# A change to a kernel

A Trainium2 kernel in raw Bass. Each change is traced through the code before it is run; then its result is given, and at the end why.

## The inputs

From the reference program:

~~~python
D_MODEL = 1024
BATCH = 1
SEQ = 512
DEPTH = 2
CHUNK = 64
N_META = 16
PAD_FRONT = 128 - N_META
Q_BLOCK = 128
NORM_EPS = 1e-6
NEG_INF = -1e30
A_HEADS = 8
A_DIM = 64
IDX_HEADS = 8
IDX_DIM = 64
IDX_SCALE = (IDX_DIM ** -0.5) * (IDX_HEADS ** -0.5)
TOPK_MAX = 256
B_HEADS = 4
B_DK = 64
B_DV = 128
GLA_GATE_RANK = 16
GLA_TAU = 16.0
C_HEADS = 4
C_DK = 64
C_DV = 128
ROPE_BASE = 10000.0
D_HEADS = 8
D_DIM = 64
REL_BUCKETS = 32
REL_MAX_DIST = 128
SPLIT_AB = (A_HEADS * A_DIM, A_HEADS * A_DIM, A_HEADS * A_DIM, A_HEADS * A_DIM,
            IDX_HEADS * IDX_DIM, IDX_DIM, IDX_HEADS,
            B_HEADS * B_DK, B_HEADS * B_DK, B_HEADS * B_DV, B_HEADS * B_DV, GLA_GATE_RANK)
SPLIT_CD = (C_HEADS * C_DK, C_HEADS * C_DK, C_HEADS * C_DV, C_HEADS * C_DV,
            D_HEADS * D_DIM, D_HEADS * D_DIM, D_HEADS * D_DIM, D_HEADS * D_DIM)
W_AB = sum(SPLIT_AB)
W_CD = sum(SPLIT_CD)
MIX_AB = A_HEADS * A_DIM + B_HEADS * B_DV
N_EVEN = (DEPTH + 1) // 2
def setup_inputs(seed=0):
    out = dict(first_inputs(seed))
    for name, value in second_inputs(seed + 1).items():
        if name != "x":
            out[name + "_2"] = value
    return out
def setup_inputs(seed=0):
    import zlib
    import numpy as np
    out = dict(_drawn_inputs(seed))
    spreads = {}
    factors = {'rel_bias': 6.849,
     'a_q_a_norm_2': 8.0,
     'a_kv_a_norm_2': 6.006,
     'a_q_head_norm_2': 8.0,
     'a_k_head_norm_2': 8.0,
     'ffn2_norm_2': 8.0,
     'a_pool_scale_2': 7.666}
    for name, (base, spread) in spreads.items():
        noise = np.random.default_rng([zlib.crc32(name.encode()), seed]).standard_normal(out[name].shape)
        drawn = base * np.exp(spread * noise) if base else spread * noise
        out[name] = __import__('jax').numpy.asarray(drawn.astype(out[name].dtype))
    for name, factor in factors.items():
        out[name] = (out[name] * factor).astype(out[name].dtype)
    return out
~~~

## The kernel

This version passes the check below. Parts that the changes do not touch are left out, as marked.

~~~python
import numpy as np
import concourse.bass as bass
from concourse import mybir
from contextlib import ExitStack
F32 = mybir.dt.float32
F32R = mybir.dt.float32r
BF16 = mybir.dt.bfloat16
ALU = mybir.AluOpType
ACT = mybir.ActivationFunctionType
AX = mybir.AxisListType
P = 128
D = 1024
KT = D // P
SEQ = 512
META = 16
T = SEQ + META
# ... lines 17 to 30 left out
LH = 4
# ... lines 32 to 45 left out
def shape_constants():
# ... lines 47 to 63 left out
    lg = np.log(1.0 - 2.0 ** (-5.0 - np.arange(LH)))
    out["decay"] = np.concatenate([np.where(same, np.exp(lg[h] * np.maximum(c - s, 0)), 0.0) for h in range(LH)], 1)
    out["chunk_tri"] = np.concatenate([same * 1.0] * 2, 1)
    i = np.arange(CH)
    out["xi"] = np.concatenate([np.exp(lg[2 * q + p // HD][:, None] * (i + 1)[None, :]) for q in range(2)], 1)
    out["zeta"] = np.stack([np.exp(lg[h] * (CH - 1 - p % CH)) for h in range(LH)], 1)
    out["zeta_meta"] = np.stack([np.exp(lg[h] * (META - 1 - np.minimum(p, META - 1))) for h in range(LH)], 1)
    out["chunk_decay"] = np.stack([np.exp(lg[2 * q + p // HD] * CH) for q in range(2)], 1)
    out["suffix"] = -1.0 * (s >= c)
    out["minus_one"] = -np.ones((P, P))
# ... lines 74 to 82 left out
    cd = ("decay", "xi", "zeta", "zeta_meta", "chunk_decay", "suffix", "not_before")
# ... lines 84 to 86 left out
    for n, a in out.items():
        i = 1 if n in cd else 2 if n in mla else 3 if n in turn else 0
# ... lines 89 to 116 left out
def weight_plan():
# ... lines 118 to 176 left out
    for q in range(D // BC):
        for part, ev in ((1, "DD"), (2, "DD"), (0, "DD")):
            blocks.append(Block(("c_w_in_2", 0), (0, D), [(part * D + q * BC, BC, 0)], ev))
# ... lines 180 to 213 left out
def program(nc, inp, const_in, buckets_in, out, bias_line):
    ctx = ExitStack()
    sems = {}
    def S(name):
        if name not in sems:
            sems[name] = ctx.enter_context(nc.semaphore(name))
        return sems[name]
    ps = ctx.enter_context(nc.psum_tensor("ps", [P, 8, 512], F32))
# ... lines 222 to 228 left out
    XA, XB = 16512, 20736
    K = [at("K0", 24960, [P, CONST_DATA[0].shape[1]]), None, None, None]
    gain = at("gain", 25600, [P, NROWS + 8])
    rstd = at("rstd", 25720, [P, T])
    tmp = at("tmp", 26248, [P, 2, T])
    rtok = at("rtok", 27304, [P, NT + 1])
    minus_r0 = at("minus_r0", 25472, [P, P], F32R)
    sum_high, sum_low = at("sum_high", 26248, [P, T], F32R), at("sum_low", 26776, [P, T], F32R)
    both_high, both_low = at("both_high", 28016, [P, SEQ], F32R), at("both_low", 28528, [P, SEQ], F32R)
    S0, GA, GB = 27312, 44760, 48984
    def const(name, c0=0, n=None, rows=P):
        pack, at_, width = CONST[name]
        return K[pack][0:rows, at_ + c0:at_ + (width if n is None else c0 + n)]
    ident = const("ident")
# ... lines 243 to 251 left out
    agT = at("agT", 34096, [P, 4, T])
# ... lines 253 to 282 left out
    weighed = at("weighed", XA, [P, 512])
    factors = at("factors", XA + 512, [P, 512])
    bm = at("bm", 17536, [P, 2, T])
    mx = at("mx", 37552, [P, 2 + 2 * HEADS, 1])
    lg = at("lg", 41840, [P, 2, T])
    pt_first = at("pt_first", 42896, [P, 2, 5 * P])
    pt = at("pt", XB, [P, 4, 5 * P])
# ... lines 290 to 372 left out
    xcols = slice(META, T)
    order = ["ab", "cd", "ffn0", "mla", "qlat", "kvlat", "ffn1", "ffn2", "conv", "ffn3"]
    LATE = ["ab", "cd", "ffn0", "mla", "ffn1", "ffn2", "conv", "ffn3"]
    LATE_GAIN = {"ab": ROW_AT["norm_g"], "cd": ROW_AT["norm_g"] + 8, "ffn0": NROWS, "mla": ROW_AT["mix_norm_2"], "ffn1": ROW_AT["ffn2_norm_2"],
# ... lines 377 to 382 left out
    tiles_before, roots_before = {}, {}
    tiles = roots = 0
    for i_, name in enumerate(order):
        tiles_before[name], roots_before[name] = (i_, tiles), roots
        tiles += {"qlat": 3, "kvlat": 2}.get(name, KT)
        roots += 2 if name == "ffn0" else 1
# ... lines 389 to 404 left out
        for c0, n, to in blk.cols:
# ... lines 406 to 409 left out
        c0, n, to = blk.cols[-1]
# ... lines 411 to 421 left out
    def seven_both(name, k):
# ... lines 423 to 426 left out
        return tparts[T_ORDER.index(name)][:, k, :, :].rearrange("p a c -> p (a c)")
    def seven_high_part(name, k):
        return seven_both(name, k)[:, 0, :] if name[0] == "B" else tparts[T_ORDER.index(name)][:, k, 0, :]
# ... lines 430 to 433 left out
    def seven_sums_dve(dve, b):
        n = SEVENS.index(b)
# ... lines 436 to 439 left out
    def seven_high(act, b):
        n = SEVENS.index(b)
# ... lines 442 to 456 left out
    def seven_pe(pe, b, f, first):
        u, n = BLOCKS[b].unit0, SEVENS.index(b)
        for j, (left, right) in enumerate(zip(LEFT, RIGHT)):
# ... lines 460 to 462 left out
            elif left in ("S2", "S4", "S3"):
                pe.wait_ge(S("gate_copy"), 3 * n + ("S2", "S4", "S3").index(left) + 1)
            elif left == "A22":
                pe.wait_ge(S("gate_mid"), n + 1)
            if first and right[0] == "T":
                pe.wait_ge(S("formed_low"), 4 * f + T_ORDER.index(right) + 1)
# ... lines 469 to 478 left out
    def seven_copy(act, b):
        n = SEVENS.index(b)
# ... lines 481 to 483 left out
    def seven_dve(dve, b, r):
        n, u = SEVENS.index(b), BLOCKS[b].unit0
        a, z = slice(0, QN), slice(QN, SEQ)
# ... lines 487 to 512 left out
    def formed_sums_dve(dve, f, names):
        b = lambda row, col: bf[:, QT * row - QT:QT * row, QN * col - QN:QN * col]
        t = lambda name: tsum[T_ORDER.index(name)][:, :, :]
        sums = {"T1": (b(1, 2), b(1, 1), 1), "T3": (b(2, 2), b(1, 2), 1), "T2": (b(2, 2), t("T1"), 1), "T4": (b(2, 1), t("T2"), 3)}
        for name in names:
            p0, p1, after = sums[name]
# ... lines 519 to 543 left out
    def split_first_high(act, h):
        ks = slice(4 * h, 4 * h + 4)
        act.wait_ge(S("raw_ready_0" if h else "raw_first"), 16)
        nc.scalar.activation(wh[:, 0, ks, :], raw[:, 0, ks, :], ACT.Copy).then_inc(S("weights_high" if h else "first_high"), 1)
    def split_low(pool, b):
# ... lines 549 to 555 left out
        for k0 in range(0, k, 2):
            if b == 0 and k0 % 4 == 0:
                pool.wait_ge(S("weights_high" if k0 else "first_high"), 1)
            ks = slice(k0, min(k, k0 + 2))
# ... lines 560 to 602 left out
                if h:
                    last.then_inc(S("unit_done"), 1)
    def unit_steps(pe, units, hi, lo):
        for b, i in units:
            wait_slot(pe, BLOCKS[b].unit0 + i)
            for k in range(BLOCKS[b].kts):
                if i == 0 and k % 2 == 0:
# ... lines 610 to 616 stand in the diff
            wait_slot(pe, blk.unit0 + i)
            for k in range(blk.kts):
                if i == 0 and k % 2 == 0:
                    pe.wait_ge(S("weights_low"), low_count(b, k))
# ... lines 621 to 627 stand in the diff
               "ffn2": evacs_before(FIRST["ffn2"], "D") - KT, "conv": evacs_before(FIRST["conv_in"], "D") - KT,
               "ffn3": evacs_before(FIRST["conv_out"], "D")}
    def late_src(name, m):
        return H[:, m, :] if name in ("ab", "cd") else H[:, m, META:T]
    def late_pair(name, m):
        return (NH1[:, m, :], NL1[:, m, :]) if name in ("ab", "cd") else (NH2[:, m, :], NL2[:, m, :])
    def late_square_at(name, m):
        return tmp[:, m % 2, 0:T] if name in ("ab", "cd") else ps[:, 6 + m % 2, :]
    def late_high(act, name, m):
        g = gain[:, LATE_GAIN[name] + m:LATE_GAIN[name] + m + 1]
        if name == "ab":
# ... lines 639 to 644 left out
    def late_square(act, name, m):
        if m >= 2:
            act.wait_ge(S("square_added"), tiles_before[name][1] + m - 1)
        if name == "ffn0":
# ... lines 649 to 651 left out
    def late_pair_act(act, name, q, b):
        late_high(act, name, 2 * q)
        if q:
            late_square(act, name, 2 * q - 1)
        if q < KT // 2 - 1:
            split_high(act, b)
            late_high(act, name, 2 * q + 1)
            late_square(act, name, 2 * q)
        else:
            late_high(act, name, KT - 1)
# ... lines 662 to 668 stand in the diff
        dve.wait_ge(S("norm_high"), tiles_before[name][1] + m + 1)
        nc.vector.scalar_tensor_tensor(out=lo, in0=late_src(name, m), scalar=g, in1=hi.bitcast(F32), op0=ALU.mult,
                                       op1=ALU.subtract).then_inc(S("norm_low"), 1)
    def late_add(dve, name, m):
        w = T if name in ("ab", "cd") else SEQ
        n = tiles_before[name][1] + m
        dve.wait_ge(S("square"), n + 1)
        if m:
            dve.wait_ge(S("square_added"), n)
            if name == "ffn0":
                nc.vector.tensor_tensor(both[:, :], ps[:, 4 + m % 2, :], both[:, :], ALU.add)
            ins = nc.vector.tensor_tensor(rstd[:, 0:w], late_square_at(name, m), rstd[:, 0:w], ALU.add)
            if name == "ffn0" and m == KT - 1:
                step(dve, ins)
                ins = nc.vector.scalar_tensor_tensor(out=both[:, :], in0=rstd[:, 0:SEQ], scalar=EPS, in1=both[:, :], op0=ALU.mult, op1=ALU.add)
            ins.then_inc(S("square_added"), 1)
        else:
            if name == "ffn0":
                nc.vector.tensor_copy(both[:, :], ps[:, 4, :])
            nc.vector.tensor_copy(rstd[:, 0:w], late_square_at(name, 0)).then_inc(S("square_added"), 1)
    def late_parts_act(act, name):
        w = T if name in ("ab", "cd") else SEQ
        act.wait_ge(S("square_added"), tiles_before[name][1] + KT)
        nc.scalar.activation(sum_high[:, 0:w], rstd[:, 0:w], ACT.Copy).then_inc(S("sum_high"), 1)
        if name == "ffn0":
            nc.scalar.activation(both_high[:, :], both[:, :], ACT.Copy).then_inc(S("sum_high"), 1)
# ... lines 695 to 711 stand in the diff
                nc.tensor.matmul(ps[0:n, 4, 300 + t:301 + t], rstd[:, c0:c0 + n], const("minus_one", 0, 1), start=True, stop=True)
            for h in range(2):
                for x, part in enumerate((sum_high, sum_low)):
                    last = nc.tensor.matmul(ps[:, 4 + h, 0:T // 2], minus_r0[:, :], part[:, h * (T // 2):(h + 1) * (T // 2)], start=x == 0, stop=x == 1)
        else:
            if name == "ffn0":
                for x, part in enumerate((both_high, both_low)):
                    nc.tensor.matmul(ps[:, 5, :], minus_r0[:, :], part[:, :], start=x == 0, stop=x == 1)
            for x, part in enumerate((sum_high, sum_low)):
                last = nc.tensor.matmul(ps[:, 4, :], minus_r0[:, :], part[:, 0:SEQ], start=x == 0, stop=x == 1)
        last.then_inc(S("norm_summed"), 1)
    def late_root_act(act, name):
        i = tiles_before[name][0]
        act.wait_ge(S("norm_summed"), i + 1)
        if name in ("ab", "cd"):
            nc.scalar.activation(rtok[0:META, 0:1], ps[0:META, 4, 300:301], ACT.Sqrt, scale=-1.0 / D, bias=EPS)
            nc.scalar.activation(rtok[:, 1:NT + 1], ps[:, 4, 301:301 + NT], ACT.Sqrt, scale=-1.0 / D, bias=EPS)
            ins = nc.scalar.activation(halves(rstd[:, :], T), banks(4, T), ACT.Sqrt, scale=-1.0 / D, bias=EPS)
        else:
            if name == "ffn0":
                nc.scalar.activation(both[:, :], ps[:, 5, :], ACT.Sqrt, scale=-1.0 / D, bias=EPS * EPS).then_inc(S("norm_root"), 1)
            ins = nc.scalar.activation(rstd[:, 0:SEQ], ps[:, 4, :], ACT.Sqrt, scale=-1.0 / D, bias=EPS)
        ins.then_inc(S("norm_root"), 1)
    def late_scale_dve(dve, name):
        i = tiles_before[name][0]
        dve.wait_ge(S("norm_root"), roots_before[name] + 1)
        if name in ("ab", "cd"):
            nc.vector.reciprocal(rtok[0:META, 0:1], rtok[0:META, 0:1])
            nc.vector.reciprocal(rtok[:, 1:NT + 1], rtok[:, 1:NT + 1]).then_inc(S("parts_ready"), 1)
        w = T if name in ("ab", "cd") else SEQ
        if name == "ffn0":
            step(dve, nc.vector.reciprocal(both[:, :], both[:, :]))
            return
        step(dve, nc.vector.reciprocal(rstd[:, 0:w], rstd[:, 0:w]))
    def final_gain_dve(dve, m):
        step(dve, nc.vector.scalar_tensor_tensor(out=H[:, m, META:T], in0=H[:, m, META:T], scalar=gain[:, ROW_AT["final_g"] + m:ROW_AT["final_g"] + m + 1],
                                                 in1=rstd[:, 0:SEQ], op0=ALU.mult, op1=ALU.mult))
    def late_ready(pe, name):
        n = tiles_before[name][1]
# ... lines 751 to 757 left out
    def lat_act(act, m):
        n = tiles_before["qlat"][1] + m
        act.wait_ge(S("evac_dve"), UNITS[BLOCKS[FIRST["mla_in"]].unit0 + LAT_UNIT[m]][1])
        nc.scalar.activation(lath[:, m, :], lat_src(m), ACT.Copy, scale=lat_gain(m)).then_inc(S("norm_high"), 1)
        if m >= 2:
            act.wait_ge(S("square_added"), n - 1)
        nc.scalar.activation(tmp[:, m % 2, 0:SEQ], lat_src(m), ACT.Square).then_inc(S("square"), 1)
    def lat_dve(dve, m):
        n = tiles_before["qlat"][1] + m
# ... lines 767 to 771 left out
        if m in (0, 3):
            nc.vector.tensor_copy(acc, tmp[:, m % 2, 0:SEQ]).then_inc(S("square_added"), 1)
        else:
            dve.wait_ge(S("square_added"), n)
            nc.vector.tensor_tensor(acc, acc, tmp[:, m % 2, 0:SEQ], ALU.add).then_inc(S("square_added"), 1)
    def lat_sum_pe(pe):
        pe.wait_ge(S("square_added"), tiles_before["kvlat"][1] + 2)
        for which in range(2):
            for t in range(NT):
                last = nc.tensor.matmul(ps[:, 4, which * NT + t:which * NT + t + 1], lat_squares[:, which, t * P:(t + 1) * P], const("minus_one", 0, 1),
                                        start=True, stop=True)
            last.then_inc(S("norm_summed"), 1)
    def lat_root_act(act):
        act.wait_ge(S("norm_summed"), tiles_before["kvlat"][0] + 1)
# ... lines 786 to 791 left out
    def lat_ready(pe, m0):
        n = tiles_before["qlat"][1] + m0
# ... lines 794 to 798 left out
    def step(eng, ins):
        key = "dve_step" if eng is dve_e[0] else "act_step" if eng is act_e[0] else "pool_step"
        chain[key] = chain.get(key, 0) + 1
# ... lines 802 to 804 left out
    def tri_const(kind):
        return (lambda p_: const("chunk_tri")) if kind == "gla" else (lambda p_: const("decay", 256 * p_, 256))
# ... lines 807 to 809 left out
    def gate_mul(dve, tag, i, src, gate, tile, off=0):
# ... lines 811 to 821 left out
        ins.then_inc(S(tag + "_gated"), 1)
# ... lines 823 to 829 left out
    def gate_act(act, tag, i, tile0, tile, off=0):
        c0, n = token_tile(tile)
        c0 -= off
        act.wait_ge(S(tag + "_gated"), i + 1)
        t4 = tmp[:, i % 2, 0:4 * n].rearrange("p (q c) -> p q c", q=4)
        nc.scalar.activation(mixparts[tag](tile0)[0][:, :, c0:c0 + n], t4, ACT.Copy).then_inc(S(tag + "_mix_high"), 1)
    class Soft:
        def __init__(self, tag, tiles, q, k, v, width, scale, bias, off, lg, pt, weighed, factors, mx, gate, tile0, meta, banks, fill=None, between=None,
                     gate_ready=None, spare=None, one_bank=False, negated=False, pairs=False):
            self.tag, self.tiles, self.q, self.k, self.v = tag, tiles, q, k, v
            self.width, self.scale, self.bias, self.off, self.lg, self.pt = width, scale, bias, off, lg, pt
            self.weighed, self.factors, self.mx, self.gate, self.tile0, self.meta = weighed, factors, mx, gate, tile0, meta
# ... lines 842 to 847 stand in the diff
        def probs(self, i):
            return pt_first[:, i % 2, :] if i < self.skip else self.pt[:, i % 4, :]
        def probs_free(self, i):
            return i - 1 if i < self.skip else i - 3
        def sums(self, ti):
            return 2 + HEADS * (ti % 2)
        def tail_slots(self, ti):
# ... lines 855 to 871 left out
    def soft_pe(pe, A, ready):
        tg = A.tag
# ... lines 874 to 891 left out
        def turn(i):
# ... lines 893 to 901 left out
            if A.meta:
                last = nc.tensor.transpose(ps[0:META, A.meta_at, 0:n], A.lg[0:n, i % 2, 0:META], ident[0:n, 0:n])
            k0 = META if A.meta else 0
            for j in range(t):
                last = nc.tensor.transpose(ps[:, A.turn_at[i % len(A.turn_at)], j * P:j * P + n], A.lg[0:n, i % 2, k0 + j * P:k0 + (j + 1) * P], ident[0:n, 0:n])
            last.then_inc(S(tg + "_probs_turned"), 1)
        def values(i):
            t, h = A.steps[i]
            c0, n = token_tile(t)
            ti, p_ = i // HEADS, h // 2
            if i + 1 >= A.skip:
# ... lines 913 to 920 stand in the diff
                for y in range(2):
                    last = nc.tensor.matmul(ps[y * HD:(y + 1) * HD, A.out_at[ti % 2], p_ * P:p_ * P + n], A.v(kt, h + y), A.probs(i + y)[:, a0:a0 + n],
                                            start=(x == 0), stop=(x == len(kts) - 1))
                    if x == len(kts) - 1:
                        last.then_inc(S(tg + "_values"), 1)
        def spread(ti):
            c0, n = A.tail_slots(ti)
# ... lines 928 to 933 left out
            for p_ in range(4):
                last = nc.tensor.transpose(ps[:, A.spread_at, p_ * P:p_ * P + n], A.factors[0:n, p_ * P:(p_ + 1) * P], ident[0:n, 0:n])
# ... lines 936 to 952 left out
    def soft_dve(dve, A, ready):
        tg = A.tag
        ready(dve)
        N = len(A.steps)
        def logits(i):
# ... lines 958 to 965 left out
            if A.negated:
                nc.vector.tensor_tensor_reduce(out=A.lg[0:n, i % 2, 0:w], in0=A.flat(i)[0:n, 0:w], in1=b, scale=A.scale(t, n, h), scalar=BIG,
                                               op0=ALU.add, op1=ALU.min, accum_out=A.mx[0:n, i % 2, :]).then_inc(S(tg + "_logits"), 1)
                return
            if A.parts(i) == 1:
                o, z = A.lg[0:n, i % 2, 0:w], ps[0:n, s0, 0:w]
            else:
                o, z, b = halves(A.lg[0:n, i % 2, 0:w], w), ps[0:n, s0:s0 + 2, 0:w // 2], halves(b, w)
            nc.vector.scalar_tensor_tensor(out=o, in0=z, scalar=A.scale(t, n, h), in1=b, op0=ALU.mult, op1=ALU.add).then_inc(S(tg + "_logits"), 1)
            dve.wait_ge(S(tg + "_logits"), i + 1)
            nc.vector.tensor_reduce(A.mx[0:n, i % 2, :], A.lg[0:n, i % 2, 0:w], AX.X, ALU.max, negate=True).then_inc(S(tg + "_max"), 1)
# ... lines 977 to 983 left out
        def invert(ti):
            c0, n = A.tail_slots(ti)
            dve.wait_ge(S(tg + "_exp"), HEADS * ti + HEADS)
            r = A.mx[0:n, A.sums(ti):A.sums(ti) + HEADS, :]
            step(dve, nc.vector.reciprocal(r, r))
            nc.vector.tensor_copy(A.factors[0:n, :].rearrange("p (h e) -> p h e", h=HEADS), r.broadcast_to([n, HEADS, HD])).then_inc(S(tg + "_recip"), 1)
        def weigh(ti):
            c0, n = A.tail_slots(ti)
            dve.wait_ge(S(tg + "_spread"), ti + 1)
            w4 = A.weighed[:, 0:4 * n].rearrange("p (q c) -> p q c", q=4)
# ... lines 994 to 1000 left out
        def gated(ti):
# ... lines 1002 to 1006 left out
            w4 = A.weighed[:, 0:4 * n].rearrange("p (q c) -> p q c", q=4)
            s4 = ps[:, A.out_at[ti % 2], :].rearrange("p (q c) -> p q c", q=4)[:, :, 0:n]
            t4 = tmp[:, ti % 2, 0:4 * n].rearrange("p (q c) -> p q c", q=4)
            nc.vector.tensor_tensor(t4, s4, w4, ALU.mult).then_inc(S(tg + "_gated"), 1)
# ... lines 1011 to 1027 left out
        ti = len(A.tiles) - 1
# ... lines 1029 to 1032 left out
    def soft_act(act, A, ready):
        tg = A.tag
        ready(act)
        N = len(A.steps)
        def exps(i):
# ... lines 1038 to 1044 left out
            x = A.sums(ti) + h
            nc.scalar.activation(A.lg[0:n, i % 2, 0:w], A.lg[0:n, i % 2, 0:w], ACT.Exp, bias=A.mx[0:n, i % 2, :], scale=-1.0 if A.negated else 1.0,
                                 accum_out=A.mx[0:n, x, :]).then_inc(S(tg + "_exp"), 1)
# ... lines 1048 to 1099 left out
    def ffn_dve(dve, f):
        formed_sums_dve(dve, f, ("T1", "T3"))
        late_scale_dve(dve, f"ffn{f}")
        r = both[:, :] if f == 0 else rstd[:, 0:SEQ]
        for b0, t0, pairs in ffn_blocks(f):
# ... lines 1105 to 1132 left out
            for m in range(KT):
                if f == 0 and t0 == 0:
                    if m == 0:
                        dve.wait_ge(S("norm_root"), roots_before["ffn0"] + 2)
                        step(dve, nc.vector.reciprocal(rstd[:, 0:SEQ], rstd[:, 0:SEQ]))
# ... lines 1138 to 1148 left out
            if t0 == GROUPS[-1][0] and AFTER[f]:
                late_add(dve, AFTER[f], KT - 1)
                late_parts_dve(dve, AFTER[f])
    def ffn_pe(pe, f):
        n2, l2, g2, gl2 = (lambda m: NH2[:, m, :]), (lambda m: NL2[:, m, :]), (lambda m: GH[:, m, :]), (lambda m: GL[:, m, :])
        for b0, t0, pairs in ffn_blocks(f):
            first = t0 == 0
            for j in range(2 * pairs):
                if BLOCKS[b0 + j].form == "S":
                    seven_pe(pe, b0 + j, f, first and t0 + j == SEVEN_FROM)
                    continue
# ... lines 1160 to 1177 left out
    def mla_between(eng, i):
        if eng is act_e[0] and i == 2:
            split_high(eng, P_OUT + 3)
        if i - 1 in MLA_ENDS:
            u = 4 + MLA_ENDS.index(i - 1)
# ... lines 1183 to 1186 left out
    mla = Soft("mla", [1, 2, 3, 4], lambda h, c0, n: qtT[0:MQK, h, c0:c0 + n], lambda h, c0, n: ktT[0:MQK, h, c0:c0 + n],
               lambda kt, h: kvtok[:, kt - 1, h * P + HD:(h + 1) * P], lambda t: P * t, lambda t, n, h: qroot[0:n, t - 1, h:h + 1],
               lambda dve, i, t, h, n, w: const("causal", SEQ - P * t, w), META, mlg, mpt, mweighed, mfactors, mmx, None, 4, False, ((0, 1), (4, 6), None, (5, 7)),
# ... lines 1190 to 1293 left out
    def rope_tables_dve(dve):
# ... lines 1295 to 1299 left out
        for which, tab in ((0, qtab), (1, ktab)):
            for x, (name, g0) in enumerate((("mcos", HD), ("msin", HD + half), ("mcos", HD + half), ("msin", HD))):
                ins = nc.vector.tensor_tensor(tab[:, x, :, :], const(name).rearrange("p (t e) -> p t e", t=NT),
# ... lines 1303 to 1343 left out
    def pool_dve(dve, g):
# ... lines 1345 to 1352 left out
        step(dve, nc.vector.tensor_tensor(src[:, 0:16], src[:, 0:16], const("pool_head", 16 * g, 16), ALU.mult))
# ... lines 1354 to 1365 left out
    def second_dve(dve):
# ... lines 1367 to 1369 left out
        def in_evict(x):
            u = BLOCKS[M_IN].unit0 + x
            n = ROPE if x == 3 else P
            dst = kr[:, :] if x == 3 else ut[:, x - 6, :] if x >= 6 else lat_src(LAT_UNIT.index(x))
            dve.wait_ge(S("unit_done"), u + 1)
            nc.vector.tensor_tensor(dst, ps[0:n, bank_of(u), :], rstd[0:n, 0:SEQ], ALU.mult).then_inc(S("evac_dve"), 1)
        for x in range(6):
            in_evict(x)
            if x in LAT_UNIT:
                lat_dve(dve, LAT_UNIT.index(x))
# ... lines 1380 to 1407 left out
        nc.vector.tensor_tensor(rsq[:, :], rstd[:, 0:SEQ], rstd[:, 0:SEQ], ALU.mult)
        step(dve, nc.vector.memset(cu[:, :, 0:2], 0.0))
        for q in range(4):
# ... lines 1411 to 1416 left out
            for i in range(2):
# ... lines 1418 to 1429 left out
                step(dve, nc.vector.tensor_tensor(cy[:, i, :], cy[:, i, :], rstd[:, 0:SEQ], ALU.mult))
# ... lines 1431 to 1445 left out
    def second_pe(pe):
# ... lines 1447 to 1458 left out
        pe.wait_ge(S("norm_low"), tiles_before["kvlat"][1] + 2)
# ... lines 1460 to 1560 left out
    def dsa_between(eng, i):
# ... lines 1562 to 1567 left out
                if end == i - 2 and dsa_units[n] == (OG - 1, 1):
                    split_high(eng, OG + 1)
            elif end == i - 1:
                dsa_evict_dve(eng, n)
        if eng is dve_e[0] and i == 7:
            eng.wait_ge(S("unit_done"), BLOCKS[ag[-1][0]].unit0 + ag[-1][1] + 1)
            step(eng, nc.vector.memset(pt[:, :, 4 * P:5 * P], 0.0))
    dsa = Soft("dsa", [0, 1, 2, 3, 4],
# ... lines 1576 to 1582 stand in the diff
            pe_e[0].wait_ge(S("evac_dve"), evacs_before(FIRST["out_dsa"], "D"))
    def units_of(name):
        b = FIRST[name]
        n = {"aq": 2, "ak": 2, "av": 2, "ag": 2, "bv": 2, "bg": 2, "iq": 2}.get(name, 1)
        return [(b + q, i) for q in range(n) for i in range(len(BLOCKS[b].evac))]
    PAIRS = HEADS // 2
    def strip_of(h, at_, n, w):
        a = strip[0:n, h, T - 1 - at_:T - at_]
# ... lines 1591 to 1605 left out
    def index_pe(pe, steps):
        pe.wait_ge(S("evac_act"), evacs_before(FIRST["bv"], "A"))
        pe.wait_ge(S("evac_dve"), 1)
        for n in range(NT * PAIRS):
# ... lines 1610 to 1613 left out
            for x in range(2):
                for h in range(2):
                    r = slice(h * HD, h * HD + HD)
# ... lines 1617 to 1725 left out
    def ab_act(act, b, i):
# ... lines 1727 to 1740 left out
        elif name in ("ag", "bg"):
            g = {"ag": agT, "bg": bgT}[name][:, m, :]
# ... lines 1743 to 1746 left out
    def ab_dve(dve, b, i):
# ... lines 1748 to 1753 left out
        if name == "aq":
            c = slice(m % 2 * halfT, (m % 2 + 1) * halfT)
            nc.vector.scalar_tensor_tensor(out=aqT[:, m // 2, c], in0=ps[:, bank_of(u), 0:halfT], scalar=HD ** -0.5, in1=rstd[:, c],
                                           op0=ALU.mult, op1=ALU.mult).then_inc(S("evac_dve"), 1)
            return
        if name == "ak":
            c = slice(m % 2 * halfT, (m % 2 + 1) * halfT)
            nc.vector.tensor_tensor(akT[:, m // 2, c], ps[:, bank_of(u), 0:halfT], rstd[:, c], ALU.mult).then_inc(S("evac_dve"), 1)
            return
        n = 40 if name == "narrow" and i else P
        dst = (baw[:, :] if i else ikT[:, :]) if name == "narrow" else {"bq": bqT, "bk": bkT, "bg": bgT, "ag": agT}[name][:, m, :]
        nc.vector.scalar_tensor_tensor(out=halves(dst, T), in0=banks(bank_of(u), T, n), scalar=HD ** -0.5 if name == "bq" else 1.0,
                                       in1=halves(rstd[0:n, :], T), op0=ALU.mult, op1=ALU.mult).then_inc(S("evac_dve"), 1)
    def cd_name(b):
        return [n for n in ("cq", "ck", "cv", "cg", "dk", "dq0", "dv0", "dg0", "dq1", "dv1", "dg1", "out_ret") if FIRST[n] <= b][-1]
    def cd_act(act, b, i):
        name = cd_name(b)
        u = BLOCKS[b].unit0 + i
        if name in ("cv", "dv0", "dv1"):
            n = token_tile(i)[1]
            act.wait_ge(S("unit_done"), u + 1)
            act.wait_ge(S("parts_ready"), 2 if name[0] in "cd" else 1)
# ... lines 1776 to 1783 left out
    def cd_dve(dve, b, i):
# ... lines 1785 to 1792 left out
        elif name in ("ck", "dk"):
            dst = {"ck": ckT, "dk": dkT}[name][:, 2 * (b - FIRST[name]) + i, :]
            nc.vector.scalar_tensor_tensor(out=halves(dst, T), in0=banks(bank_of(u), T), scalar=HD ** -0.5 if name == "ck" else 1.0,
                                           in1=halves(rstd[:, :], T), op0=ALU.mult, op1=ALU.mult).then_inc(S("evac_dve"), 1)
        else:
            dst, m = {"cq": (cqT, 0), "cg": (cgT, 2 * (b - FIRST["cg"])), "dq0": (dqT, 0), "dq1": (dqT, 2), "dg0": (dgT, 0), "dg1": (dgT, 2)}[name]
            nc.vector.scalar_tensor_tensor(out=dst[:, m + i, :], in0=ps[:, bank_of(u), :], scalar=HD ** -0.5 if name in ("dq0", "dq1") else 1.0,
                                           in1=rstd[:, META:T], op0=ALU.mult, op1=ALU.mult).then_inc(S("evac_dve"), 1)
# ... lines 1801 to 1809 left out
    def rotate_pe(pe):
        pe.wait_ge(S("evac_dve"), evacs_before(FIRST["cv"], "D"))
        for i in range(4):
            if i == 3:
                pe.wait_ge(S("rotated_read"), 2)
            if i < 2:
                last = nc.tensor.matmul(ps[:, 4 + i, :], const("rot"), cqT[:, i, :], start=True, stop=True)
            else:
                for h in range(2):
                    last = nc.tensor.matmul(ps[:, 6 - 2 * (i % 2) + h, 0:halfT], const("rot"), ckT[:, i - 2, h * halfT:(h + 1) * halfT], start=True, stop=True)
            last.then_inc(S("rotated"), 1)
    def rotate_dve(dve, i):
# ... lines 1822 to 1827 left out
        if i < 2:
            ins = nc.vector.tensor_tensor(t0, ps[:, 4 + i, :], const("sin")[:, META:T], ALU.mult)
        else:
            ins = nc.vector.tensor_tensor(halves(t0, T), banks(6 - 2 * (i % 2), T), halves(const("sin"), T), ALU.mult)
        ins.then_inc(S("rotated_read"), 1)
        dve.wait_ge(S("rotated_read"), i + 1)
        step(dve, nc.vector.tensor_tensor(tmp[:, 1, 0:w], x[:, p_, :], const("cos")[:, T - w:T], ALU.mult))
        nc.vector.tensor_tensor(x[:, p_, :], t0, tmp[:, 1, 0:w], ALU.add).then_inc(S("rotary_done"), 1)
    def decayed_dve(dve):
        dve.wait_ge(S("rotary_done"), 4)
        for p_ in range(2):
            xi = const("xi", p_ * CH, CH).rearrange("p (a i) -> p a i", a=1).broadcast_to([P, 8, CH])
# ... lines 1840 to 1859 left out
    ret = Linear("ret", cqx, cqT, ckT, ckT, kh1, cv, tri_const("ret"), lambda p_, c: const("chunk_decay", p_, 1), state1, att1, ob1, stat1, cgT,
# ... lines 1861 to 1873 left out
    def keys_act(act, L):
        for t in range(NT + 1):
            n = token_tile(t)[1]
            act.wait_ge(S(L.tag + "_keys_turned"), t + 1)
            if L.zeta:
                for h in range(LH):
                    z = const("zeta" if t else "zeta_meta", h, 1, n)
# ... lines 1881 to 1884 left out
    def lin_turn(pe, L, t):
# ... lines 1886 to 1888 left out
        if k:
            pe.wait_ge(S(L.tag + "_gated"), k)
# ... lines 1891 to 1893 left out
    def lin_pe(pe, L, steps):
        tg = L.tag
        pe.wait_ge(S(tg + "_keys_out"), NT + 1)
        def begin(i):
# ... lines 1898 to 1900 left out
            if k >= 0:
                if k:
                    pe.wait_ge(S(tg + "_att_out"), k)
                for h in range(2):
                    r = slice(h * HD, h * HD + HD)
# ... lines 1906 to 1909 left out
            if p_ and t - L.tiles_off >= 2:
                pe.wait_ge(S(tg + "_gated"), t - L.tiles_off - 1)
# ... lines 1912 to 1920 left out
        for i in range(L.first, NL_):
# ... lines 1922 to 1936 left out
            for ci in range(2 if t else 0):
                pe.wait_ge(S(tg + "_state"), state_of(i, ci))
                x0 = c0 - L.off + ci * CH
                for h in range(2):
                    r = slice(h * HD, h * HD + HD)
# ... lines 1942 to 1961 left out
        tg = L.tag
# ... lines 1963 to 2003 left out
        tg = L.tag
# ... lines 2005 to 2036 left out
    def sb_rows(n):
        p, h, part = sb_task(n)
        return slice(h * HD, h * HD + META) if part == 3 else slice(0, P)
    def sb_pe(pe, steps):
        def z(f):
            p = f // 2
            for g in range(2):
                part = 2 * (f % 2) + g
# ... lines 2045 to 2048 left out
                tiles = ((4, 0, 128), (3, 128, 256)) if part == 0 else ((3 - part, 0, TASK_AT[part][1] - TASK_AT[part][0]),)
                for i, at_, w in tiles:
                    k0, kn = token_tile(i)
                    for h in range(2):
                        r = slice(h * HD, h * HD + HD)
                        rows = slice(h * HD, h * HD + META) if part == 3 else slice(0, P)
                        last = nc.tensor.matmul(ps[rows, 2 * g + h, at_:at_ + w], dkT[r, p, k0:k0 + kn], dqT[r, p, SEQ - w:SEQ],
                                                start=at_ == 0, stop=True, skip_group_check=True)
                        if part == 3:
                            last.then_inc(S("sb_z"), 1)
                if part == 3:
                    continue
# ... lines 2061 to 2064 left out
        def sums(f, between):
            for j in range(4):
# ... lines 2067 to 2070 left out
                p, h, part = sb_task(n)
                if part == 3:
                    continue
                a, b = SOFT_AT[part]
# ... lines 2075 to 2078 left out
                if part == 0:
                    nc.tensor.matmul(o[:, 256:384], minus_r[:, :], soft_hi[:, h, 0:P], start=False, stop=False, skip_group_check=True)
                    last = nc.tensor.matmul(o[:, 256:384], minus_r[:, :], soft_lo[:, h, P:2 * P], start=False, stop=True, skip_group_check=True)
                elif part == 1:
                    pe.wait_ge(S("sb_later"), 6 * p + h + 1)
                    last = nc.tensor.matmul(o[:, 128:384], const("minus_one"), later[:, h, 640:896], start=False, stop=True, skip_group_check=True)
                else:
                    pe.wait_ge(S("sb_later"), 6 * p + 2 + h + 1)
                    last = nc.tensor.matmul(o[:, 128:512], const("minus_one"), later[:, h, 128:512], start=False, stop=True, skip_group_check=True)
# ... lines 2088 to 2092 left out
            for x in (0, 256):
                for h in range(2):
# ... lines 2095 to 2097 left out
                    nc.tensor.matmul(ps[r, 2 + h, x:x + 256], const("suffix")[r, r], soft[r, h, a + x:a + x + 256], start=False, stop=False, skip_group_check=True)
            pe.wait_ge(S("sb_later"), 6 * p + 6)
            for x in (0, 256):
                for h in range(2):
                    r = sb_rows(4 * f + 2 + h)
                    last = nc.tensor.matmul(ps[r, 2 + h, x:x + 256], const("minus_one", 0, META), later[:, h, a + x:a + x + 256], start=False, stop=True, skip_group_check=True)
# ... lines 2104 to 2116 left out
        for f in range(PHASES):
# ... lines 2118 to 2127 left out
            sooner, between = SB_SOONER.get(f, (0, 0))
# ... lines 2129 to 2132 left out
            sums(f, between)
# ... lines 2134 to 2138 left out
    def sb_dve(dve):
        def negative(n):
            p, h, part = sb_task(n)
            a, b = SOFT_AT[part]
# ... lines 2143 to 2146 left out
        def softplus(n):
            p, h, part = sb_task(n)
            a, b = SOFT_AT[part]
# ... lines 2150 to 2152 left out
        def carry(f, part, h):
            dve.wait_ge(S("sb_soft"), 4 * f + 2 * (part % 2) + h + 1)
            if part == 0:
                ins = nc.vector.tensor_tensor(later[:, h, 640:896], soft[:, h, 256:512], soft[:, h, 0:256], ALU.add)
            elif part == 1:
# ... lines 2158 to 2163 left out
        def low(n):
            p, h, part = sb_task(n)
            a, b = SOFT_AT[part]
            dve.wait_ge(S("sb_soft_high"), 3 * (n // 8) * 2 + n % 8 + 1)
            dve.wait_ge(S("sb_later"), 6 * p + 2 * part + h + 1)
# ... lines 2169 to 2175 left out
        for f in range(PHASES):
            for j in range(4):
                negative(4 * f + j)
            if f == 0:
# ... lines 2180 to 2185 left out
                nc.vector.tensor_copy(suffix_r[:, :], const("suffix"))
                ins = nc.vector.tensor_copy(minus_r[:, :], const("minus_one"))
# ... lines 2188 to 2205 left out
    def sb_act(act):
        def weights(n):
            p, h, part = sb_task(n)
            a, b = TASK_AT[part]
            kn = META if part == 3 else P
# ... lines 2211 to 2214 left out
        def soft_of(n):
            p, h, part = sb_task(n)
            return soft[sb_rows(n), h, SOFT_AT[part][0]:SOFT_AT[part][1]]
# ... lines 2218 to 2223 left out
        def high_soft(n):
            p, h, part = sb_task(n)
            a, b = SOFT_AT[part]
# ... lines 2227 to 2258 left out
    def out_tail_dve(dve, b0, wide, after):
# ... lines 2260 to 2274 left out
        late_parts_dve(dve, after)
# ... lines 2276 to 2311 left out
    def _(pool):
        for b in range(OG + 1):
            split_low(pool, b)
        for i in range(HEADS, 5 * HEADS):
# ... lines 2316 to 2327 left out
            if i in (9, 13, 17, 23):
                split_low(pool, OG + 1 + (9, 13, 17, 23).index(i))
# ... lines 2330 to 2333 left out
    def _(act):
# ... lines 2335 to 2350 left out
        late_high(act, "ab", 0)
        late_high(act, "ab", 1)
        split_first_high(act, 1)
        late_high(act, "ab", 2)
        late_high(act, "ab", 3)
        split_high(act, 1)
        for m in range(4, KT):
            late_high(act, "ab", m)
        act.wait_ge(S("bias_line_ps"), 1)
        nc.scalar.activation(line[:, 0:512], ps[0:HEADS, 5, :], ACT.Copy).then_inc(S("bias_rows"), 1)
# ... lines 2361 to 2367 stand in the diff
        late_root_act(act, "ab")
        ab_act(act, FIRST["narrow"], 0)
        ab_act(act, FIRST["narrow"], 1)
        index_act(act)
        for b in range(FIRST["bv"], FIRST["aq"]):
            if b == FIRST["bv"] + 1:
                keys_act(act, gla)
            for i in range(3 if b == FIRST["bv"] else 0, len(BLOCKS[b].evac)):
# ... lines 2376 to 2384 left out
        out_tail_act(act, OG + 4, "cd")
        late_root_act(act, "cd")
# ... lines 2387 to 2393 left out
        out_tail_act(act, C_OUT, "ffn0")
        second_act(act)
    @block.vector
    def _(dve):
# ... lines 2398 to 2404 left out
            dve.wait_ge(S("turned_in"), 2 * t + 2)
            nc.vector.tensor_copy(H[:, 0:4, META + t * P:META + (t + 1) * P], ps[:, 4 + (2 * t + 1) % 4, :].rearrange("p (k n) -> p k n", k=4)).then_inc(S("h_done"), 1)
        dve.wait_ge(S("gain_turned"), 1)
        nc.vector.tensor_copy(gain[:, 0:NROWS], ps[:, 0, 0:NROWS]).then_inc(S("gain_done"), 1)
        t = NT - 1
        nc.vector.tensor_copy(H[:, 4:8, META + t * P:META + (t + 1) * P], ps[:, 4 + (2 * t + 2) % 4, :].rearrange("p (k n) -> p k n", k=4)).then_inc(S("h_done"), 1)
        for m in range(KT):
# ... lines 2412 to 2422 stand in the diff
        index_dve(dve)
        nc.vector.memset(av[:, 0, :], 0.0).then_inc(S("av_zero"), 1)
        for n, _ in enumerate(topk_steps(dve, (0, 1))):
            if n == BG_ROUNDS[0]:
                ab_dve(dve, FIRST["bg"], 0)
            if n == BG_ROUNDS[1]:
                ab_dve(dve, FIRST["bg"], 1)
# ... lines 2430 to 2444 left out
        out_tail_dve(dve, OG + 4, True, "cd")
        late_scale_dve(dve, "cd")
        dve.wait_ge(S("side_in"), 64)
        nc.vector.tensor_copy(ident16[:, :], ident)
        nc.vector.tensor_copy(mask16[:, :], const("not_before")).then_inc(S("mask_in"), 1)
# ... lines 2450 to 2458 left out
        out_tail_dve(dve, C_OUT, False, "ffn0")
        second_dve(dve)
    @block.tensor
    def _(pe):
# ... lines 2463 to 2489 left out
        ready = late_ready(pe, "ab")
# ... lines 2491 to 2498 left out
        late_sum_pe(pe, "ab")
        gemm(pe, FIRST["narrow"], n1, l1)
        pe.wait_ge(S("bias_rows"), 2)
        pe.wait_ge(S("norm_root"), roots_before["ab"] + 1)
        index_pe(pe, unit_steps(pe, bq + bk, n1, l1))
        for b in range(FIRST["bv"], FIRST["aq"]):
            if b == FIRST["bv"] + 1:
# ... lines 2506 to 2510 left out
                continue
# ... lines 2512 to 2537 left out
        for b in range(C0, FIRST["dq0"]):
# ... lines 2539 to 2541 left out
            elif b == FIRST["cg"]:
# ... lines 2543 to 2547 left out
                continue
# ... lines 2549 to 2551 left out
            gemm(pe, b, hi, lo, late_ready(pe, "cd") if b == C0 else None, "cd" if b == C0 else None)
# ... lines 2553 to 2566 left out
def kernel(**inputs):
# ... lines 2568 to 2580 left out
    with program(nc, inp, [inp[f"const{i}"] for i in range(4)], inp["buckets"], out, bias_line):
# ... lines 2582 to 2584 left out
~~~

## The check

Each version is built for the chip and then run in the instruction-level simulator with its race detector on. The run must end, and the outputs must be finite and agree with the reference within bounds. A version can fail by a data race, a semaphore race, a deadlock, NaN or inf, wrong values, a read of memory that it has not written, or a refusal by the build. The simulator fills memory that was never written with NaN and refuses most reads of bytes that still belong to an earlier tile.

## Change 1, to the kernel above

~~~diff
--- before.py
+++ after.py
@@ -610,7 +610,7 @@
                     pe.wait_ge(S("weights_low"), low_count(b, k))
                 gemm_k(pe, b, i, k, hi, lo)
                 yield
-    SUMS_AT = {"cd": (1, 3), "ffn0": (1, KT - 1)}
+    SUMS_AT = {"cd": (1, 5), "ffn0": (1, KT - 1)}
     def gemm(pe, b, hi, lo, ready=None, sums=None):
         blk = BLOCKS[b]
         for i in range(len(blk.evac)):
@@ -621,7 +621,7 @@
                 if i == 0 and ready:
                     ready(k)
                 gemm_k(pe, b, i, k, hi, lo)
-                if sums and (i, k) == SUMS_AT.get(sums, (0, KT - 1)):
+                if sums and (i, k) == SUMS_AT.get(sums, (1, 3)):
                     late_sum_pe(pe, sums)
     H_READY = {"cd": evacs_before(FIRST["out_dsa"], "D"), "ffn0": evacs_before(FIRST["out_sb"], "D"),
                "mla": evacs_before(FIRST["mla_in"], "D") - KT, "ffn1": evacs_before(FIRST["mla_out"], "D"),
@@ -662,7 +662,8 @@
             split_high(act, b)
             late_square(act, name, KT - 2)
             late_square(act, name, KT - 1)
-            late_parts_act(act, name)
+            if name != "ab":
+                late_parts_act(act, name)
     def late_low(dve, name, m):
         g = gain[:, LATE_GAIN[name] + m:LATE_GAIN[name] + m + 1]
         hi, lo = late_pair(name, m)
@@ -695,17 +696,18 @@
     def late_parts_dve(dve, name):
         w = T if name in ("ab", "cd") else SEQ
         n = sums_before(name)
-        if name == "ab":
-            nc.vector.tensor_copy(minus_r0[:, :], const("minus_one"))
         dve.wait_ge(S("sum_high"), n + 1)
         nc.vector.tensor_tensor(sum_low[:, 0:w], rstd[:, 0:w], sum_high[:, 0:w].bitcast(F32), ALU.subtract).then_inc(S("sum_low"), 1)
         if name == "ffn0":
             dve.wait_ge(S("sum_high"), n + 2)
             nc.vector.tensor_tensor(both_low[:, :], both[:, :], both_high[:, :].bitcast(F32), ALU.subtract).then_inc(S("sum_low"), 1)
     def sums_before(name):
-        return LATE.index(name) + (LATE.index(name) > LATE.index("ffn0"))
+        return LATE.index(name) - 1 + (LATE.index(name) > LATE.index("ffn0"))
     def late_sum_pe(pe, name):
-        pe.wait_ge(S("sum_low"), sums_before(name) + (2 if name == "ffn0" else 1))
+        if name == "ab":
+            pe.wait_ge(S("square_added"), tiles_before[name][1] + KT)
+        else:
+            pe.wait_ge(S("sum_low"), sums_before(name) + (2 if name == "ffn0" else 1))
         if name in ("ab", "cd"):
             for t in range(NT + 1):
                 c0, n = token_tile(t)
@@ -842,6 +844,7 @@
             self.score_at, self.turn_at, self.meta_at, self.out_at = banks
             self.fill, self.between, self.gate_ready, self.spare = fill, between, gate_ready, spare
             self.one_bank, self.negated, self.pairs = one_bank, negated, pairs
+            self.out_deep = len(set(self.out_at))
             self.skip = HEADS * meta
             self.steps = [(t, h) for t in tiles for h in range(HEADS)]
             self.spread_at = self.meta_at if meta else self.turn_at[0]
@@ -913,8 +916,8 @@
                 pe.wait_ge(S(tg + "_turned_out"), i + 2 - A.skip)
             if A.meta:
                 pe.wait_ge(S(tg + "_meta_out"), i + 2)
-            if h == 0 and ti >= 2:
-                pe.wait_ge(S(tg + "_gated"), ti - 1)
+            if h == 0 and ti >= A.out_deep:
+                pe.wait_ge(S(tg + "_gated"), ti + 1 - A.out_deep)
             kts = ([0] if A.meta else []) + list(range(1, t + 1))
             for x, kt in enumerate(kts):
                 a0 = 4 * P if kt == 0 else (kt - 1) * P
@@ -1576,7 +1579,7 @@
                lambda h, c0, n: aqT[(h % 2) * HD:(h % 2) * HD + HD, h // 2, c0:c0 + n],
                lambda h, c0, n: akT[(h % 2) * HD:(h % 2) * HD + HD, h // 2, c0:c0 + n],
                lambda kt, h: av[:, kt, h * HD:(h + 1) * HD],
-               lambda t: META + P * t, lambda t, n, h: -1.0, None, 0, lg, pt, weighed, factors, mx, agT, 0, True, ((0, 5), (2,), 3, (4, 7)),
+               lambda t: META + P * t, lambda t, n, h: -1.0, None, 0, lg, pt, weighed, factors, mx, agT, 0, True, ((0, 5), (2, 7), 3, (4, 4)),
                None, dsa_between, lambda e: e.wait_ge(S("gate_silu"), 8), lambda i: dsa_spare(i), negated=True, pairs=True)
     def dsa_spare(i):
         if i == 4 * HEADS:
@@ -2361,7 +2364,6 @@
         nc.scalar.activation(line[:, 512:BIAS_SPAN], ps[0:HEADS, 6, 0:BIAS_SPAN - 512], ACT.Copy).then_inc(S("bias_rows"), 1)
         for m in range(KT):
             late_square(act, "ab", m)
-        late_parts_act(act, "ab")
         for b in range(2):
             for i in range(2):
                 ab_act(act, b, i)
@@ -2412,11 +2414,11 @@
             late_low(dve, "ab", m)
         for m in range(KT):
             late_add(dve, "ab", m)
-        late_parts_dve(dve, "ab")
         dve.wait_ge(S("gain_done"), 1)
         g1, g2 = ROW_AT["final_g"], ROW_AT["ffn1_norm_2"]
         step(dve, nc.vector.tensor_tensor(gain[:, NROWS:NROWS + KT], gain[:, g1:g1 + KT], gain[:, g2:g2 + KT], ALU.mult))
         late_scale_dve(dve, "ab")
+        nc.vector.tensor_copy(minus_r0[:, :], const("minus_one"))
         dve.wait_ge(S("parts_ready"), 1)
         ab_dve(dve, FIRST["narrow"], 0)
         ab_dve(dve, FIRST["narrow"], 1)
~~~

### Trace

1. Hunks in order.
 - `SUMS_AT["cd"]` moves from (1, 3) to (1, 5), so the "cd" sum is issued later in `gemm`.
 - The default in `SUMS_AT.get` goes from (0, KT - 1) to (1, 3), for names outside the table.
 - `late_pair_act` skips `late_parts_act` when the name is "ab".
 - `late_parts_dve` loses the "ab" copy into `minus_r0`. `sums_before` drops by one. `late_sum_pe` for "ab" waits on `square_added` instead of `sum_low`.
 - `Soft` gains `out_deep`, and `values` waits on `_gated` with it.
 - The dsa banks change: turn (2,) to (2, 7), out (4, 7) to (4, 4).
 - The ACT block drops `late_parts_act(act, "ab")`.
 - The DVE block drops `late_parts_dve(dve, "ab")` and adds the `minus_r0` copy after `late_scale_dve(dve, "ab")`.

2. Counts of `sum_high` and `sum_low`. "ab" no longer increments either. LATE is ab 0, cd 1, ffn0 2, mla 3. `sums_before` gives cd 0, ffn0 1, mla 3 - 1 + 1 = 3. cd increments to 1 and waits for 0 + 1. ffn0 increments to 2 and 3; the DVE waits for 2 and 3, and PE waits for `sum_low` 1 + 2 = 3. mla waits for 4 and is the fourth. The renumbering agrees with the removed increments.

3. The new "ab" wait. `tiles_before["ab"]` is (0, 0), so PE waits for `square_added` >= 0 + 8. `late_add` increments once for each of m = 0..7, the last after the final addition into `rstd[:, 0:T]`. So `rstd` is complete when PE passes, and the `ps[0:n, 4, 300 + t]` matmuls, which read `rstd` and `const("minus_one")`, have a proper producer.

4. What does PE read next for "ab"? The hunk covers old lines 695 to 711, ending at `c0, n = token_tile(t)`. The following printed lines are unchanged and stand in the branch `if name in ("ab", "cd")`: `for x, part in enumerate((sum_high, sum_low)):` and `nc.tensor.matmul(ps[:, 4 + h, 0:T // 2], minus_r0[:, :], part[...], start=x == 0, stop=x == 1)`. The branch has no separate path for "ab". Four matmuls therefore use `minus_r0` as the stationary operand: h = 0 and 1, columns 0:264 and 264:528, with two parts each.

5. Who writes `minus_r0` before that? The old copy stood in `late_parts_dve` for "ab", ahead of the `sum_low` increment that PE awaited. The new copy stands after `late_scale_dve(dve, "ab")`. That function begins with `dve.wait_ge(S("norm_root"), roots_before[name] + 1)`, here norm_root >= 1. `norm_root` is incremented by `late_root_act("ab")`, which first waits for `norm_summed` >= 1. `norm_summed` is incremented by the last matmul of `late_sum_pe(pe, "ab")`. So the copy always runs after the matmuls that read it. It is not a race: the order is fixed, with the write last.

6. Do the bytes hold anything else? `minus_r0` is at 25472 with 128 words, ending at 25600 where `gain` begins. K0 starts at 24960; its width is in the left-out lines, though the layout leaves 512 words. No printed tensor other than this one is placed at 25472 to 25600. On the printed lines the region is unwritten, so the simulator has NaN there.

7. Who writes `sum_high` and `sum_low` for "ab"? Both producers were removed. They lie at 26248 and 26776, which are `tmp[:, 0, :]` and `tmp[:, 1, :]`, since `tmp` is [P, 2, T] and T = 528. `late_square_at("ab", m)` puts squares at `tmp[:, m % 2, 0:T]`, so at this point they hold the squares of m = 6 and m = 7. Those bytes are written, and `square_added` >= 8 orders the writes before PE. Even with a valid -1 matrix, however, the result on a chip would be the sum of two tiles' squares rather than eight, and so a wrong norm.

8. Propagation. A matmul computes `lhsT.T @ rhs`, by the Trainium skill's TensorE page, so every output of the 128 columns of `minus_r0` sums 128 products with a NaN factor. `ps[:, 4:6, 0:264]` becomes NaN. `late_root_act("ab")` takes Sqrt into `rstd`, the DVE takes the reciprocal, and `ab_dve` multiplies `rstd` into aqT, akT, ikT and the rest. The NaN reaches the attention inputs on every schedule.

9. Can something end the run earlier? PE's wait for `square_added` is met by `late_add`, whose `square` increments come from ACT's loop over `late_square(act, "ab", m)`; that loop remains. The removed ACT `late_parts_act` also removes its wait for all squares being added; the printed next use of `tmp` on ACT for this stage is beyond the norm. No deadlock appears before the bad matmuls.

10. The default (1, 3) in `gemm`. It matters only for names outside the table passed as `sums`, and if that block's `blk.evac` had one unit the sum would never be issued and its waiters would hang. The calls and evac lengths are left out, and they come after "ab".

11. dsa output bank. `len(set((4, 4)))` is 1, so for ti = 1, h = 0 PE waits for `_gated` >= 1 and for ti = 4 it waits for 4. That protects the single bank 4: `gated(ti)` reads it before the next tile starts. Tuples with two distinct banks give ti - 1, as formerly. Whether the DVE reaches `gated(ti - 1)` without later values depends on left-out lines.

12. dsa turn banks. `turn` indexes `i % 2`, so banks 2 and 7 alternate, and bank 7 is no longer an output bank. Its other possible users are in left-out lines. Nothing here precedes the "ab" norm.

13. Weighing: the certain fault is the "ab" sum. PE reads `minus_r0` before its first write, with a semaphore chain that forces that order, and the parts are stale squares. The unwritten matrix gives NaN in PSUM first; the stale parts lie behind it. The forecast is NaN on the way, with the unwritten read as its cause and the hang in step 10 only possible and later.

Verdict before the run: it produces NaN or inf (chance of passing: 3 in 100).

### Result

The version read memory that it had not written, or went out of bounds.

~~~text
RuntimeError: Attempt to read data for sbuf tensor minus_r0_58 (id: 15) accessed memory that's uninitialized
~~~

## Trying a fix

Step 5 found it: the message's `minus_r0` is the tile of steps 4 to 6, and `_58` and `id: 15` only label it. The "ab" sum has to multiply `const("minus_one")` by the finished `rstd`, which also removes the stale parts of step 7; moving the copy would leave those.

~~~diff
--- before.py
+++ after.py
@@ -713,7 +713,8 @@
                 c0, n = token_tile(t)
                 nc.tensor.matmul(ps[0:n, 4, 300 + t:301 + t], rstd[:, c0:c0 + n], const("minus_one", 0, 1), start=True, stop=True)
+            left, parts = (const("minus_one"), (rstd,)) if name == "ab" else (minus_r0[:, :], (sum_high, sum_low))
             for h in range(2):
-                for x, part in enumerate((sum_high, sum_low)):
-                    last = nc.tensor.matmul(ps[:, 4 + h, 0:T // 2], minus_r0[:, :], part[:, h * (T // 2):(h + 1) * (T // 2)], start=x == 0, stop=x == 1)
+                for x, part in enumerate(parts):
+                    last = nc.tensor.matmul(ps[:, 4 + h, 0:T // 2], left, part[:, h * (T // 2):(h + 1) * (T // 2)], start=x == 0, stop=x == len(parts) - 1)
         else:
             if name == "ffn0":
~~~

`square_added` >= 8 orders the full `rstd` before PE, and both operands are F32 and written. The last matmul still increments `norm_summed`, so ACT overwrites `rstd` only afterwards; "cd" finds `minus_r0` written. No space is added. What remains is what the first fault hid: the single dsa output bank may deadlock if `spread` follows the next tile's values, bank 7 may have another user, and the (1, 3) default needs two units. A pass is more likely than not. Chance of passing: 72 in 100.

The patched version passed the check.

The pass confirms that the "ab" sum now reads written operands, and that the renumbered waits hold; the patched version was not run on a chip. The patch cures the fault and adds no wait. It gives up no line of the change. The new default does need a second unit in any block it serves, by the printed `gemm`. A dsa deadlock, a conflicting user of bank 7 and a served block with only one unit were possibilities that rested on left-out lines; the check met none of them, and no hunk was tested alone.

## Why change 1 failed

Every operand of a plain matmul has to be written before its first read. That rule comes from the code and the simulator's refusal. Before the change, `late_parts_dve` made the copy ahead of the `sum_low` increment that PE awaited, and the same increment covered both parts. A chip would be harmed too: by the code nothing has yet written the stationary operand, and even with -1 there the parts would hold only the squares of m = 6 and 7.

The trace in hindsight. Steps 4, 5 and 6 decided it, and they hold. The forecast of the kind of failure did not: the verdict and step 13 expected NaN, but the run stopped at the read itself, so the spread described in step 8 never came about in the run.

Step 7's second fault, the stale `sum_high` and `sum_low`, is absent from the patched version, whose "ab" path reads neither. Steps 10, 11 and 12 rested in part on left-out lines. The patched version keeps the (1, 3) default, `out_deep` and the dsa banks, and the check found no hang or conflict there. The recounts of `sums_before` (0, 1, 3) and of the addresses hold.

To carry over. When a change removes or moves the producer of an operand, look for every consumer that remains, those in a shared branch included, and follow a moved write's waits back to see whether they depend on such a consumer.
